# A change to a kernel

A Trainium2 kernel in raw Bass. Each change is traced through the code before it is run; then its result is given, and at the end why.

## The inputs

From the reference program:

~~~python
D_MODEL = 1024
BATCH = 1
SEQ = 256
DEPTH = 1
CHUNK = 64
EPS = 1e-6
D_CONV = D_MODEL
CONV_K = 31
SSM_EXPAND = 2
D_INNER = SSM_EXPAND * D_MODEL
SSM_HEADDIM = 64
SSM_HEADS = D_INNER // SSM_HEADDIM
SSM_GROUPS = 4
SSM_HPG = SSM_HEADS // SSM_GROUPS
SSM_STATE = 128
SSM_CONV_K = 4
N_BRANCHES = 2
IN_GLU = 2 * D_CONV
IN_Z = D_INNER
IN_XBC = D_INNER + 2 * SSM_GROUPS * SSM_STATE
IN_DT = SSM_HEADS
IN_GATE = N_BRANCHES * D_MODEL
D_IN_PROJ = IN_GLU + IN_Z + IN_XBC + IN_DT + IN_GATE
MOE_GROUPS = 8
MOE_EXPERTS_PER_GROUP = 8
N_EXPERTS = MOE_GROUPS * MOE_EXPERTS_PER_GROUP
MOE_TOP_K = 2
D_FF_EXPERT = D_MODEL // 2
MOE_BLOCK = 128
DEPTH_2 = 2
MLA_HEADS = 8
MLA_NOPE = 64
MLA_ROPE = 32
MLA_QK = MLA_NOPE + MLA_ROPE
MLA_V = 64
MLA_Q_RANK = 384
MLA_KV_RANK = 256
ROPE_BASE = 10000.0
Q_BLOCK = 128
GLA_HEADS = 4
GLA_DK = 64
GLA_DV = 128
GLA_GATE_RANK = 16
GLA_TAU = 16.0
GLA_CHUNK = 64
S5_CH = 512
S5_GROUP = 16
S5_GROUPS = S5_CH // S5_GROUP
S5_STATE = 64
def setup_inputs(seed=0):
    out = dict(first_inputs(seed))
    for name, value in second_inputs(seed + 1).items():
        if name != "x":
            out[name + "_2"] = value
    return out
def setup_inputs(seed=0):
    import zlib
    import numpy as np
    out = dict(_drawn_inputs(seed))
    spreads = {}
    factors = {'norm1_g': 7.474,
     'cv_dw_b': 8.0,
     'cv_ln_g': 8.0,
     'cv_ln_b': 8.0,
     'ssm_conv_b': 8.0,
     'd_skip': 99.575,
     'ssm_norm_g': 8.0,
     'b_grp': 8.0,
     'b_er': 7.026,
     'norm1_g_2': 2.864,
     'mla_q_norm_g_2': 8.0,
     'mla_kv_norm_g_2': 8.0,
     'mla_q_head_g_2': 8.0,
     'mla_k_head_g_2': 8.0,
     'gla_b_gate_2': 2.951,
     'gla_out_g_2': 5.898,
     's5_lam_re_2': 64.0,
     's5_lam_im_2': 16.573,
     's5_b_re_2': 31.744,
     's5_b_im_2': 31.768,
     's5_c_re_2': 32.36,
     's5_c_im_2': 32.544,
     's5_log_dt_2': 21.202,
     's5_b_glu_2': 58.622,
     'gate_b_2': 8.0,
     'norm2_g_2': 4.143}
    for name, (base, spread) in spreads.items():
        noise = np.random.default_rng([zlib.crc32(name.encode()), seed]).standard_normal(out[name].shape)
        drawn = base * np.exp(spread * noise) if base else spread * noise
        out[name] = jnp.asarray(drawn.astype(out[name].dtype))
    for name, factor in factors.items():
        out[name] = (out[name] * factor).astype(out[name].dtype)
    return out
~~~

## The kernel

This version passes the check below. Parts that the changes do not touch are left out, as marked.

~~~python
from contextlib import ExitStack
import numpy as np
import concourse.bass as bass
from concourse import mybir
F32 = mybir.dt.float32
I32 = mybir.dt.int32
U32 = mybir.dt.uint32
F32R = mybir.dt.float32r
ALU = mybir.AluOpType
ACT = mybir.ActivationFunctionType
AX = mybir.AxisListType
D = 1024
T = 256
# ... lines 14 to 20 left out
NEXP = 64
# ... lines 22 to 33 left out
CONST = [("ident", 128), ("ones", 128), ("amask", 128), ("lmask", 128), ("before", 128), ("iota", 256), ("upto", 64),
# ... lines 35 to 37 left out
    at, out = 0, {}
# ... lines 39 to 42 left out
AFTER = {
# ... lines 44 to 47 left out
    "groot": ("uc_high", 8), "gsq": ("xa", 24), "head_root": ("xt", 24), "mg_high": ("yc_high", 8), "n_high": ("z_high", 8), "hid_high": ("zg", 32),
    "at": ("centred", 8), "bc": ("col", 1), "branch": ("conv", 24), "demodulated": ("decay", 32), "fraction": ("dt", 1), "gate_in": ("gt", 4),
    "gqk": ("mod", 12), "h_mid": ("mu", 1), "h_out": ("n1_scaled", 8), "head_sum": ("pads", 2), "hid_low": ("rest", 1), "hid_sq": ("taps", 8),
    "inner": ("ut", 8), "ket": ("uc_low", 8), "latent": ("uc_unit", 8), "mg": ("weighed", 32), "mg_low": ("xdt", 8), "n_low": ("y", 16),
    "n_mid": ("yc", 8), "neg_max": ("yc_low", 8), "oa": ("yz", 16), "ob": ("z_low", 8), "oc": ("zn", 16), "outer": ("eps", 2),
}
class Line:
    def __init__(self, e, sem):
        self.e, self.sem, self.count, self.last = e, sem, {}, None
    def after(self, *results):
        for r in results:
            self.e.wait_ge(*r)
        if not results and self.last is not None:
            self.e.wait_ge(*self.last)
            self.last = None
        return self.e
    def done(self, ins, sem=None):
        sem = self.sem if sem is None else sem
        n = self.count[sem.name] = self.count.get(sem.name, 0) + 1
        ins.then_inc(sem, 1)
        self.last = (sem, n)
        return self.last
class Ring:
    def __init__(self, e, banks, named, emptied):
        self.e, self.banks, self.open, self.named, self.emptied = e, list(banks), set(), named, emptied
    def take(self, name):
        b = next(b for b in self.banks if b not in self.open)
        self.banks.remove(b)
# ... lines 76 to 81 stand in the diff
    def until(self, b, sem, n):
        self.open.discard(b)
        self.emptied[b] = (sem, n)
class Kernel:
    def __init__(self, nc, ctx, a, out):
        self.nc, self.ctx, self.a, self.out = nc, ctx, a, out
        self.sems = {}
        self.pb = [ctx.enter_context(nc.psum_tensor(f"pb{i}", [128, 512], F32)) for i in range(8)]
        self.h = self.sb("h", [128, NK, T])
        po, pn = offsets(PAR)
        co, cn = offsets(CONST)
        ro, rn = offsets(ROWS)
        self.par_t, self.const_t, self.rows_t = self.sb("par", [128, pn]), self.sb("const", [128, cn]), self.sb("rows", [128, rn])
        self.par = lambda name: self.par_t[:, po[name][0]:po[name][0] + po[name][1]]
        self.con = lambda name: self.const_t[:, co[name][0]:co[name][0] + co[name][1]]
        self.row = lambda name: self.rows_t[:, ro[name][0]:ro[name][0] + ro[name][1]]
        self.mod = self.sb("mod", [128, 48])
        self.gain = self.sb("gain", [128, 16])
        self.misc = self.sb("misc", [128, 256])
        self.tab = self.sb("tab", [128, NMORE + 4], I32)
        with ExitStack() as first:
            self.ring = first.enter_context(nc.sbuf_tensor("ring", [128, NSLOT, 4096], F32))
            self.ar = first.enter_context(nc.sbuf_tensor("ar", [128, 93, 256], F32))
        self.sb("raw", [128, 2, 4096])
        self.parts = self.sb("parts", [128, 4, 4096], F32R)
        self.act = self.sb("act", [128, 80, 256], F32R)
        self.eps = self.misc[:, 0:1]
        self.quarter = self.misc[:, 2:3]
        self.sc = self.misc[:, 8:16]
        self.held, self.bank = {}, {}
# ... lines 112 to 118 left out
    def at(self, name, n):
        return self.s(name), AFTER[name][1] + n if name in AFTER else n
# ... lines 121 to 131 left out
        return dst.rearrange("p (k n) -> p k n", k=shape[1]) if len(shape) == 3 else dst
    def turn(self, e, out, x, n=128):
        return e.transpose(out, x, self.con("ident")[0:n, 0:n])
    def group(self, e, out, pairs):
        for i, (l, r) in enumerate(pairs):
            ins = e.matmul(out, l, r, start=(i == 0), stop=(i == len(pairs) - 1))
        return ins
def w_tile(w, k0, k1, c0, c1):
    return w[128 * k0:128 * k1, c0:c1].rearrange("(k p) n -> p k n", p=128)
SQ = {"n1": 0, "y": 8, "ln": 24, "h": 32, "moe": 40, "in0": 48, "cq0": 56, "ckv0": 59, "mid0": 61, "in1": 69, "cq1": 77, "ckv1": 80,
      "mid1": 82}
ROOT = {"n1": 0, "y": 1, "ln": 5, "h": 6, "moe": 7, "in0": 8, "cq0": 9, "ckv0": 10, "mid0": 11, "in1": 12, "cq1": 13, "ckv1": 14, "mid1": 15}
SUMS = 7
def square(k, o, x, g):
    if g >= 2:
        o.e.wait_ge(*k.at("squared_sum", g - 1))
    o.done(o.after().activation(k.tiles(85 + g % 2, 1)[:, 0, :], x, ACT.Square), k.s("square"))
def square_sum(k, e, g, r, first, last):
    e.wait_ge(*k.at("square", g + 1))
    if first and r:
        e.wait_ge(*k.at("root", r))
    e.matmul(k.pb[SUMS][:, 0:T], k.con("ones"), k.tiles(85 + g % 2, 1)[:, 0, :], start=first, stop=last).then_inc(k.s("squared_sum"), 1)
def root(k, o, r, end, width):
    o.e.wait_ge(*k.at("squared_sum", end))
    if r:
        o.e.wait_ge(*k.at("inverse", r))
    o.done(o.after().activation(k.tiles(87, 1)[:, 0, :], k.pb[SUMS][:, 0:T], ACT.Sqrt, scale=1.0 / width, bias=k.eps), k.s("root"))
def inverse(k, o, r):
# ... lines 160 to 165 stand in the diff
    out = [("ada", blk) for blk in range(4)]
    for blk in range(2):
        out += [("b", blk), ("a", blk)]
    out += [("x", blk) for blk in range(6)] + [("dt", 0)]
    n = 0
    for h in range(34):
        if fills_at(h):
            if n % 4 == 0:
                out.append(("f", n // 4))
            n += 1
        if h % 4 == 0 and h < 32:
            out.append(("ada", 4 + h // 4))
    return out
LOADS = mixer_loads()
TAIL_LOADS = [("cv", 0), ("f", 7), ("cv", 1)] + [("ssm", i) for i in range(4)] + [("mix", i) for i in range(2)]
AFTER.update({f"layer_slot{i}": (f"slot{i}", 16 * len(LOADS[i::4])) for i in range(4)})
AFTER.update({f"ff_raw{i}": (f"raw{i}", 16 * len(TAIL_LOADS[i::2])) for i in range(2)})
TAIL_GROUPS = [4, 8, 10, 12, 14, 16, 20, 24]
def mixer_used(k, what, i):
    name, n = {"ada": ("ada_rows", i + 1), "b": ("mm_b", 4 * i + 4), "a": ("mm_a", 4 * i + 4), "x": ("mm_x", 4 * i + 4),
               "dt": ("mm_dt", 1), "f": ("mm_f", 4 * i + 4)}[what]
    return k.at(name, n)
def mixer_slot(k, e, what, i, shape):
    n = LOADS.index((what, i))
    e.wait_ge(*k.at(f"slot{n % 4}", 16 * (n // 4 + 1)))
    return k.slot(n % 4, shape)
def mixer_sp(k, e):
    a, w_in = k.a, k.a["w_in"]
# ... lines 194 to 196 left out
    for n, (what, i) in enumerate(LOADS):
# ... lines 198 to 200 left out
        wide = 32 if what == "dt" else 512
        w = a["w_ada"] if what == "ada" else w_in
        e.dma_start(k.slot(n % 4, [128, 8, wide]), w_tile(w, 0, 8, c0, c0 + wide)).then_inc(k.s(f"slot{n % 4}"), 16)
# ... lines 204 to 239 left out
        self.ycl, self.ych = k.act[:, 16:24, :], k.act[:, 0:8, :]
def halves(k, j, shape):
    n = shape[0] * shape[1]
    return [k.parts[:, 2 - 2 * (j % 2) + i, 0:n].rearrange("p (k n) -> p k n", k=shape[0]) for i in range(2)]
def ada_rows(k, e, ring, blk):
    w = mixer_slot(k, e, "ada", blk, [128, 8, 512])
    b = ring.take(("ada", blk))
    for i in range(2):
        for j in range(4):
            kt = 2 * j + i
            ins = e.matmul(k.pb[b][32 * j:32 * j + 32, :], k.sc[:, kt:kt + 1].to_broadcast([128, 32]), w[:, kt, :], start=(i == 0), stop=(i == 1))
    ins.then_inc(k.s("ada_rows"), 1)
    ring.until(b, *k.at("ada_row", blk + 1))
def ada_columns(k, e, ring, blk):
    b = ring.take(("mod", blk))
    e.wait_ge(*k.at("ada_row", blk + 1))
    for i in range(4):
        ins = e.matmul(k.pb[b][:, i:i + 1], k.scratch(17, 512)[:, 128 * i:128 * i + 128], k.con("first"), start=True, stop=True)
    ins.then_inc(k.s("ada_columns"), 1)
    ring.until(b, *k.at("mod", blk + 1))
def mixer_pe(k, e, emptied):
    m_ = Mix(k)
    n1, uc, xa, z = m_.n1, m_.uc, m_.xa, m_.z
    ring = Ring(e, [0, 1, 2, 3, 4, 5, 6], k.bank, emptied)
    e.wait_ge(*k.at("const", 16))
    for i in range(8):
        square_sum(k, e, i, 0, i == 0, i == 7)
    e.wait_ge(*k.at("silu_c", 1))
# ... lines 268 to 279 stand in the diff
        for i in range(4):
            b, ins = product(("b", 4 * blk + i), w, 128 * i)
            ins.then_inc(k.s("mm_b"), 1)
            ring.until(b, *k.at("sg", 4 * blk + i + 1))
        w = mixer_slot(k, e, "a", blk, [128, 8, 512])
        for i in range(4):
            b, ins = product(("a", 4 * blk + i), w, 128 * i)
            ins.then_inc(k.s("mm_a"), 1)
            ring.until(b, *k.at("ut", 4 * blk + i + 1))
    for blk in range(6):
        w = mixer_slot(k, e, "x", blk, [128, 8, 512])
        for i in range(4):
            b, ins = product(("x", 4 * blk + i), w, 128 * i)
            ins.then_inc(k.s("mm_x"), 1)
            ring.until(b, *k.at("xt", 4 * blk + i + 1))
    b, ins = product(("dt", 0), mixer_slot(k, e, "dt", 0, [128, 8, 32]), 0, 32)
# ... lines 296 to 301 stand in the diff
    ins.then_inc(k.s("dt_turned"), 1)
    ring.until(b, *k.at("col", 1))
    fills = [0]
    sums = []
    def filler():
        n = fills[0]
        if n == 32:
            return
        fills[0] += 1
        if n // 4 == 7:
            e.wait_ge(*k.at("raw1", 16))
            w = k.slot(1, [128, 8, 512])
        elif n % 4 == 0:
            w = mixer_slot(k, e, "f", n // 4, [128, 8, 512])
        else:
            w = k.slot(LOADS.index(("f", n // 4)) % 4, [128, 8, 512])
        b, ins = product(("f", n), w, 128 * (n % 4))
        ins.then_inc(k.s("mm_f"), 1)
        ring.until(b, *k.at("zg", n + 1))
    def prepare(grp):
        bm, cm = xa[:, 16 + grp, :], xa[:, 20 + grp, :]
        b = ring.take(("cb", grp))
        p = k.pb[b]
        e.wait_ge(*k.at("xa", 24))
        e.matmul(p[:, 0:256], bm[:, 0:128], cm, start=True, stop=True)
        e.matmul(p[:, 256:384], bm[:, 128:256], cm[:, 128:256], start=True, stop=True).then_inc(k.s("cb"), 1)
        ring.until(b, *k.at("gt", grp + 1))
        for tt in range(2):
# ... lines 330 to 334 left out
    def decay(h):
# ... lines 336 to 338 left out
        e.matmul(k.pb[b][:, 0:T], k.con("ident")[0:32, h:h + 1].to_broadcast([32, 128]), m_.cs, start=True, stop=True).then_inc(k.s("cs_row"), 1)
# ... lines 340 to 380 left out
    k.group(e, k.pb[b][:, 0:T], [(k.con("ones"), uc[:, m, :]) for m in range(8)]).then_inc(k.s("mean_sum"), 1)
# ... lines 382 to 453 left out
    o.done(o.after().activation(m_.ex, m_.ex, ACT.Exp, scale=-1.0))
    o.done(o.after().activation(m_.ea, k.par("alog")[0:32, :], ACT.Exp))
    o.done(o.after().activation(m_.ex, m_.ex, ACT.Ln, bias=1.0), k.s("ln1p"))
# ... lines 457 to 543 left out
def mixer_ve(k, e, o):
# ... lines 545 to 566 left out
    def run_taps(n):
        for _ in range(min(n, ready[0] - taps[0])):
# ... lines 569 to 600 left out
    for i in range(2):
        s = slice(128 * i, 128 * i + 128)
        o.done(o.after().tensor_tensor_scan(cs[:, s], k.con("ones")[0:32, :], ex[:, s], 0.0, ALU.mult, ALU.add))
# ... lines 604 to 606 left out
    def prepare(grp):
# ... lines 608 to 610 left out
        o.done(e.tensor_tensor(gtb[:, 0:128], p[:, 0:128], k.con("lmask"), ALU.mult))
        o.done(e.tensor_copy(gtb[:, 128:256], p[:, 128:256]))
        o.done(e.tensor_tensor(gtb[:, 256:384], p[:, 256:384], k.con("lmask"), ALU.mult), k.s("gt"))
        for tt in range(2):
# ... lines 615 to 710 left out
class Moe:
    def __init__(self, k):
# ... lines 713 to 715 left out
        self.at, self.f = 0, k.flat(64, 2048)
        pair = lambda n: self.new(2 * n).rearrange("p (t n) -> p t n", t=2)
        self.lg = pair(72)
        self.gm, self.em, self.em2, self.gi, self.ei, self.ei2, self.oh8, self.el, self.el2 = (pair(8) for _ in range(9))
        self.pr = pair(64)
        self.neg, self.ssum, self.gif, self.eif, self.eif2, self.dv, self.ex = (self.new(2) for _ in range(7))
        self.junk = pair(8)
        self.ef, self.wt, self.dst = (pair(2) for _ in range(3))
        self.oh, self.ppr = (self.new(256).rearrange("p (t j n) -> p t j n", t=2, j=2) for _ in range(2))
        self.asg = pair(64)
        self.cnt, self.nb, self.bend, self.bs = (self.new(1)[0:64, :] for _ in range(4))
        self.over, self.cmp, self.dg = self.new(8)[0:64, :], self.new(NMORE)[0:64, :], self.new(64)[0:64, :]
        self.pos, self.far, self.base, self.first = (pair(2) for _ in range(4))
# ... lines 729 to 739 left out
QUADS = NEXP // 4
# ... lines 741 to 746 left out
def in_pair(q):
    return q % 2 if q < QUADS else 0
def all_quads(k, e, quad):
    for q in range(QUADS):
        if q == QUADS - 1:
# ... lines 752 to 754 left out
    in_sections(k, e, quad, count, QUADS)
# ... lines 756 to 760 left out
            in_sections(k, e, quad, count, q + 1)
def moe_sp(k, e):
    a = k.a
    def used(n):
        q, r, half = n // 24, n % 24 // 8, n % 8 // 4
        return k.at("mm_13", 4 * q + 2 * r + half + 1) if r < 2 else k.at("mm_2", 2 * q + half + 1)
    def quad(q):
        if q == NEAR // 4:
            e.wait_ge(*k.at("table", 2))
        if q >= NEAR // 4:
            xs = [e.value_load(k.tab[0:1, 4 * q - NEAR + j:4 * q - NEAR + j + 1], min_val=0, max_val=NEXP - 1) for j in range(4)]
        for r, name in enumerate(("w1", "w3", "w2")):
            kt = 4 if r < 2 else 2
            for half in range(2):
                for j in range(4):
                    n = 24 * q + 8 * r + 4 * half + j
                    if n >= HALVES:
                        e.wait_ge(*used(n - HALVES))
                    elif n >= 4 and n % 4 == 0:
                        e.wait_ge(*k.at("mm_tail", 20 if n == 4 else 24))
                    w = a[name][4 * q + j:4 * q + j + 1] if q < NEAR // 4 else a[name][bass.ds(xs[j], 1)]
                    src = w.rearrange("a (p k) n -> p (a k) n", p=128)[:, kt * half:kt * half + kt, :]
                    e.dma_start(half_slot(k, n, [128, kt, 2048 // kt]), src).then_inc(k.s(f"expert{n % HALVES}"), 16)
    all_quads(k, e, quad)
def moe_pe(k, e, emptied):
    v = Moe(k)
    emptied[SUMS] = k.at("root", ROOT["h"] + 1)
    ring = Ring(e, [0, 1, 2, SUMS], k.bank, emptied)
# ... lines 789 to 794 stand in the diff
            ins = e.matmul(k.pb[lg[tt]][:, 0:72], v.n2[:, i, 128 * tt:128 * tt + 128], v.wr[:, i, :], start=(i == 0), stop=(i == 7))
    ins.then_inc(k.s("mm_rt"), 1)
    for tt in range(2):
        ring.until(lg[tt], *k.at("lg", tt + 1))
    for tt in range(2):
        for half in range(2):
            b = ring.take(("nt", 2 * tt + half))
            for i in range(4):
                ins = k.turn(e, k.pb[b][:, 128 * i:128 * i + 128], v.n2[:, 4 * half + i, 128 * tt:128 * tt + 128])
            ins.then_inc(k.s("n2_turned"), 1)
# ... lines 805 to 810 stand in the diff
        ring.until(b, *k.at("pos", tt + 1))
    more = ring.take(("count", 0))
    k.group(e, k.pb[more][0:64, 0:1], [(v.asg[:, i, :], ones[:, 0:1]) for i in range(2)]).then_inc(k.s("counted"), 1)
    def count_more(step):
        p = k.pb[more]
        e.wait_ge(*k.at("blocks", step))
        if step == 1:
            k.group(e, p[0:64, 2:3], [(k.con("upto")[0:64, :], v.nb)]).then_inc(k.s("counted"), 1)
        else:
            e.matmul(p[0:1, 4:4 + NMORE], ones[0:64, 0:1], v.cmp, start=True, stop=True)
            e.matmul(p[0:1, 4 + NMORE:5 + NMORE], v.nb, ones[0:64, 0:1], start=True, stop=True)
            e.matmul(p[:, PLACES:PLACES + 64], ones[0:64, :], v.dg, start=True, stop=True).then_inc(k.s("counted"), 1)
            ring.until(more, *k.at("dst", 2))
    def slot(n, shape):
        e.wait_ge(*k.at(f"expert{n % HALVES}", 16 * (n // HALVES + 1)))
        return half_slot(k, n, shape)
    def combine(q):
        i = in_pair(q)
# ... lines 829 to 834 stand in the diff
        for m in range(8):
            ins = e.matmul(moe_sum(k, m), v.yb[i][:, 128 * m:128 * m + 128], v.swt[i], start=(q == 0 and m % 2 == 0), stop=(q == QUADS - 1 and m % 2 == 1))
        ins.then_inc(k.s("moe_summed" if q == QUADS - 1 else "combined"), 1)
# ... lines 838 to 843 stand in the diff
            b = ring.take(("xg", 2 * q + half))
            for m in range(4):
                kt = 4 * half + m
                ins = k.group(e, k.pb[b][:, 128 * m:128 * m + 128], [(v.nt[:, tt, kt:1024:8], v.sel[i][:, tt, :]) for tt in range(2)])
            ins.then_inc(k.s("mm_xg"), 1)
            ring.until(b, *k.at("xg", 2 * q + half + 1))
        if q == 0:
            count_more(1)
        elif q < QUADS:
            combine(q - 1)
        e.wait_ge(*k.at("xg", 2 * q + 2))
        for r in range(2):
            b = ring.take(("h", 2 * q + r))
            for half in range(2):
                w = [slot(24 * q + 8 * r + 4 * half + j, [128, 4, 512]) for j in range(4)]
                for m in range(4):
                    kt = 4 * half + m
                    for j in range(4):
                        ins = e.matmul(k.pb[b][32 * j:32 * j + 32, :], v.xg[i][:, kt, 32 * j:32 * j + 32], w[j][:, m, :], start=(kt == 0), stop=(kt == 7))
                ins.then_inc(k.s("mm_13"), 1)
            if q == 0 and r == 0:
                count_more(2)
            ring.until(b, *k.at("gated" if r else "silu_h", q + 1))
            if r == 0:
                b = ring.take(("swt", q))
                e.wait_ge(*k.at("sw", q + 1))
                for tt in range(2):
                    ins = k.turn(e, k.pb[b][:, 128 * tt:128 * tt + 128], v.sw[i][:, tt, :])
                ins.then_inc(k.s("sw_turned"), 1)
                ring.until(b, *k.at("swt", q + 1))
        b = ring.take(("ht", q))
        e.wait_ge(*k.at("gated", q + 1))
        for m in range(4):
            ins = k.turn(e, k.pb[b][:, 128 * m:128 * m + 128], v.hs[i][:, m:512:4])
        ins.then_inc(k.s("h_turned"), 1)
        ring.until(b, *k.at("ht", q + 1))
# ... lines 880 to 885 stand in the diff
                for c in range(2):
                    for j in range(4):
                        ins = e.matmul(k.pb[yb[c]][32 * j:32 * j + 32, :], v.ht[i][:, kt, 32 * j:32 * j + 32], w[j][:, m, 512 * c:512 * c + 512],
                                       start=(kt == 0), stop=(kt == 3))
            ins.then_inc(k.s("mm_2"), 1)
        ring.until(yb[0], *k.at("y_low", q + 1))
        ring.until(yb[1], *k.at("y_high", q + 1))
        if q >= QUADS:
            combine(q)
    kept = {}
    all_quads(k, e, lambda q: (kept.update(emptied) if q == QUADS else None, quad(q)))
    combine(QUADS - 1)
    emptied.update(kept)
    e.wait_ge(*emptied.pop(SUMS))
    for m in range(8):
        emptied[3 + m // 2] = k.at("h_moe", m + 1)
    e.wait_ge(*k.at("root", ROOT["moe"]))
    for m in range(8):
        e.wait_ge(*k.at("square", SQ["moe"] + 2 * m + 2))
        e.matmul(k.pb[SUMS][:, :], k.con("ones"), both_squares(k, m).rearrange("p t n -> p (t n)"), start=(m == 0), stop=(m == 7)).then_inc(k.s("squared_sum"), 2)
def moe_ac(k, e, o):
    v = Moe(k)
    root(k, o, ROOT["h"], SQ["moe"], D)
    for i in range(8):
        e.wait_ge(*k.at("n2_scaled", i + 1))
        o.done(o.after().activation(v.n2[:, i, :], v.n2[:, i, :], ACT.Identity, bias=k.mod[:, 24 + i:25 + i]), k.s("n2"))
    for n in range(4):
        e.wait_ge(*k.at("n2_turned", n + 1))
        o.done(o.after().activation(v.nt[:, n // 2, 512 * (n % 2):512 * (n % 2) + 512], k.pb[k.bank["nt", n]][:, :], ACT.Copy), k.s("nt"))
    for tt in range(2):
        e.wait_ge(*k.at("neg", tt + 1))
        o.done(o.after().activation(v.junk[:, tt, :], v.lg[:, tt, 0:8], ACT.Exp, bias=v.neg[:, tt:tt + 1], accum_out=v.ssum[:, tt:tt + 1]), k.s("group_sum"))
        e.wait_ge(*k.at("dv", tt + 1))
        o.done(o.after().activation(v.ex[:, tt:tt + 1], v.dv[:, tt:tt + 1], ACT.Exp), k.s("ex"))
    def quad(q):
        i = in_pair(q)
        e.wait_ge(*k.at("mm_13", 4 * q + 2))
        if q >= 2:
            e.wait_ge(*k.at("h_turned", q - 1))
        o.done(o.after().activation(v.hs[i], k.pb[k.bank["h", 2 * q]][:, :], ACT.Silu), k.s("silu_h"))
        e.wait_ge(*k.at("sw_turned", q + 1))
        if q >= 2:
            e.wait_ge(*k.at("combined", q - 1))
        o.done(o.after().activation(v.swt[i], k.pb[k.bank["swt", q]][:, 0:256], ACT.Copy), k.s("swt"))
        e.wait_ge(*k.at("mm_2", 2 * q + 2))
        o.done(o.after().activation(v.yb[i][:, 0:512], k.pb[k.bank["yb", 2 * q]][:, :], ACT.Copy), k.s("y_low"))
    all_quads(k, e, lambda q: (o.after() if q == QUADS else None, quad(q)))
# ... lines 933 to 945 left out
def moe_ve(k, e, o):
    v = Moe(k)
    iota, lg = k.con("iota"), v.lg
# ... lines 949 to 955 left out
    both = range(2)
# ... lines 957 to 963 left out
    t = [o.done(o.after(t[tt]).tensor_scalar(v.oh8[:, tt, :], iota[:, 0:8], v.gif[:, one[tt]], None, ALU.is_equal)) for tt in both]
    t = [o.done(o.after(t[tt]).tensor_tensor(v.pr[:, tt, :].rearrange("p (g n) -> p g n", n=8), lg[:, tt, 8:72].rearrange("p (g n) -> p g n", n=8),
                                             v.oh8[:, tt, :].unsqueeze(2).to_broadcast([128, 8, 8]), ALU.mult)) for tt in both]
    for tt in both:
# ... lines 968 to 972 left out
    t = [o.done(o.after(t[tt]).tensor_scalar(v.el2[:, tt, :], iota[:, 0:8], v.eif[:, one[tt]], -3.0e38, ALU.is_equal, ALU.mult)) for tt in both]
    f = [o.done(e.scalar_tensor_tensor(v.ef[:, tt, 0:1], v.gif[:, one[tt]], 8.0, v.eif[:, one[tt]], ALU.mult, ALU.add)) for tt in both]
    t = [o.done(o.after(t[tt]).tensor_tensor(v.el2[:, tt, :], v.el2[:, tt, :], v.el[:, tt, :], ALU.add)) for tt in both]
    for tt in both:
        o.done(o.after(f[tt]).tensor_scalar(v.oh[:, tt, 0, :], iota[:, 0:64], v.ef[:, tt, 0:1], None, ALU.is_equal))
# ... lines 978 to 981 left out
    t = [o.done(o.after(t[tt]).tensor_scalar(v.oh[:, tt, 1, :], iota[:, 0:64], v.ef[:, tt, 1:2], None, ALU.is_equal)) for tt in both]
    for tt in both:
        o.done(o.after(t[tt]).tensor_tensor(v.asg[:, tt, :], v.oh[:, tt, 0, :], v.oh[:, tt, 1, :], ALU.add), k.s("asg"))
    for tt in both:
# ... lines 986 to 988 left out
    for tt in both:
# ... lines 990 to 995 left out
    for tt in both:
# ... lines 997 to 1002 left out
        for tt in both:
            o.done(o.after(t[tt]).tensor_tensor(v.wt[:, tt, 1:2], v.wt[:, tt, 0:1], v.ex[:, one[tt]], ALU.mult))
    def count_more(step):
        p = k.pb[k.bank["count", 0]]
        e.wait_ge(*k.at("counted", step + 1))
        if step == 0:
            o.done(o.after().tensor_copy(v.cnt, p[0:64, 0:1]))
            o.done(o.after().tensor_scalar(v.over, k.con("kthr")[0:64, :], v.cnt, None, ALU.is_lt))
            o.done(o.after().tensor_reduce(v.nb, v.over, AX.X, ALU.add), k.s("blocks"))
        elif step == 1:
            o.done(o.after().tensor_copy(v.bend, p[0:64, 2:3]))
            o.done(o.after().tensor_scalar(v.cmp, iota[0:64, 0:NMORE], v.bend, None, ALU.is_ge))
            o.done(o.after().tensor_scalar(v.bs, v.bend, v.nb, float(BLKROWS), ALU.subtract, ALU.mult))
            o.done(o.after().tensor_scalar(v.bs, v.bs, k.con("shift")[0:64, :], None, ALU.add))
            o.done(o.after().tensor_scalar(v.dg, k.con("ident")[0:64, 0:64], v.bs, None, ALU.mult), k.s("blocks"))
# ... lines 1018 to 1029 left out
    def quad(q):
# ... lines 1031 to 1035 left out
        t = [[o.done(e.tensor_scalar(v.eq[:, tt, j, :], iota[:, 0:128], 128.0 * q, place[:, tt, j:j + 1], ALU.add, ALU.is_equal)) for j in both] for tt in both]
        for tt in both:
# ... lines 1038 to 1054 left out
        for tt in both:
# ... lines 1056 to 1068 left out
    all_quads(k, e, lambda q: (o.after() if q == QUADS else None, quad(q)))
# ... lines 1070 to 1076 left out
    o.done(o.after().tensor_tensor(summed, k.pb[SUMS][:, T:2 * T], inv, ALU.mult))
# ... lines 1078 to 1094 left out
def emptied(name, l):
# ... lines 1096 to 1099 left out
def after_unit(k, e, l, name):
    sem, n = emptied(name, l)
    e.wait_ge(*k.at(sem, n))
class Units:
    def __init__(self, parts):
        self.parts, self.n = parts, 0
    def more(self, count=1):
        for _ in range(count):
            if self.n < FRONT or self.late:
                self.n += next(self.parts, 0)
# ... lines 1110 to 1113 left out
def weave(units, mla, s5, decays, gla):
    tracks = [s5]
    def side(steps, tiles):
        for _ in range(steps):
            for track in tracks:
                next(track, None)
# ... lines 1120 to 1127 left out
    tracks.pop()
    for _ in decays:
# ... lines 1130 to 1133 left out
    for _ in s5:
# ... lines 1135 to 1159 left out
        self.at = k.scratch(17, 512).rearrange("p (b n) -> p b n", b=2)
# ... lines 1161 to 1191 left out
class Slots:
    def __init__(self, k, l):
        self.k, self.l, self.at, self.count = k, l, 0, [0] * 4
        self.free = [None] * 4
    def load(self, e, name, shape, src):
        i = next(j % 4 for j in range(self.at, self.at + 4) if self.free[j % 4] != "held")
        self.at = i + 1
# ... lines 1199 to 1210 left out
    for i, (name, cols, at, n, on) in enumerate(UNITS):
# ... lines 1212 to 1217 left out
def layer_sp(k, e, l, slots):
# ... lines 1219 to 1259 left out
    for br, (name, _) in enumerate(BRANCHES):
# ... lines 1261 to 1277 left out
    for tt in range(2):
        yield 1, 1
        for i in range(2):
            yield 1, 1
            yield 1, 1
    yield "projected"
    yield "decays"
    for step in range(4):
        yield 2, 1
        yield 1, 1
def gla_steps():
    yield 2, 2
    yield 2, 1
    yield 2, 1
    yield 2, 1
    yield 2, 1
    yield 8, 4
def layer_pe(k, e, l, emptied_by):
    v = Layer(k, l)
    n = v.n
    ring, s5_ring, mla_ring = (Ring(e, banks, k.bank, emptied_by) for banks in ([0, 1], [2, 3], [5, 6, 7]))
    def landed(name, shape):
        i, count = k.held[l, name]
        e.wait_ge(*k.at(f"layer_slot{i}", count))
        return k.slot(i, shape)
    def unit_parts():
        for i, (name, cols, at, wide, on) in enumerate(UNITS):
            if cols:
# ... lines 1306 to 1311 stand in the diff
                ins = k.group(e, k.pb[b][:, 0:wide], [(n[:, j, ts], w[:, j, at:at + wide]) for j in range(8)])
            else:
                ins = k.group(e, k.pb[b][0:wide, 0:T], [(w[:, j, at:at + wide], n[:, j, :]) for j in range(8)])
            ins.then_inc(k.s("mm_unit"), 1)
            sem, count = emptied(name, l)
            ring.until(b, *k.at(sem, count))
            yield 1
    units = Units(unit_parts())
    def mla():
        for key, x in ((f"cq{l}", 3), (f"ckv{l}", 2)):
            for i in range(x):
                square_sum(k, e, SQ[key] + i, ROOT[key], i == 0, i == x - 1)
        emptied_by[SUMS] = k.at("root", ROOT[f"ckv{l}"] + 1)
        yield 1, 2
        wq, wk = landed("wq", [128, 3, 768]), landed("wk", [128, 2, 1024])
        e.wait_ge(*k.at("latent", 5 * l + 5))
        for tt in range(2):
            ts = slice(128 * tt, 128 * tt + 128)
            for hb in range(2):
                at = 4 * l + 2 * tt + hb
                b = mla_ring.take(("q", at))
                k.group(e, k.pb[b][:, 0:384], [(v.cq[:, j, ts], wq[:, j, 384 * hb:384 * hb + 384]) for j in range(3)]).then_inc(k.s("mm_q"), 1)
                mla_ring.until(b, *k.at("qm", at + 1))
                b = mla_ring.take(("kv", at))
                k.group(e, k.pb[b][:, :], [(v.ckv[:, j, ts], wk[:, j, 512 * hb:512 * hb + 512]) for j in range(2)]).then_inc(k.s("mm_kv"), 1)
                mla_ring.until(b, *k.at("v", at + 1))
# ... lines 1338 to 1343 stand in the diff
                    b = mla_ring.take(("qkt", at))
                    for j in range(4):
                        ins = k.turn(e, k.pb[b][0:96, 128 * j:128 * j + 128], x[:, 4 * hb + j, :])
                    ins.then_inc(k.s("mm_turn"), 1)
                    mla_ring.until(b, *k.at("qkt", at + 1))
                yield 1, 1
        yield "decays"
        e.wait_ge(*k.at("qkt", 8 * l + 8))
        for step in range(4):
            tt, hb = divmod(step, 2)
            nk, ts = 128 * (tt + 1), slice(128 * tt, 128 * tt + 128)
            for j2 in range(2):
                at = 8 * l + 2 * step + j2
                b = mla_ring.take(("score", at))
                for j in range(2):
                    h = 4 * hb + 2 * j2 + j
                    ins = e.matmul(k.pb[b][:, 256 * j:256 * j + nk], v.qt[0:96, h, ts], v.kt[0:96, h, 0:nk], start=True, stop=True)
                ins.then_inc(k.s("mm_s"), 1)
                mla_ring.until(b, *k.at("scored", at + 1))
            yield 2, 1
            ob = mla_ring.take(("o", 4 * l + step))
            e.wait_ge(*k.at("prob", 4 * l + step + 1))
            for kt in range(tt + 1):
                at = prob_turned(l, step, kt)
                b = mla_ring.take(("pt", at))
                for j in range(4):
                    ins = k.turn(e, k.pb[b][:, 128 * j:128 * j + 128], v.sc[step % 2][:, j, 128 * kt:128 * kt + 128])
                ins.then_inc(k.s("mm_pt"), 1)
# ... lines 1372 to 1379 left out
    def decays():
# ... lines 1381 to 1383 left out
        for i in range(2):
            if i or l:
                e.wait_ge(*k.at("gate_in", 2 * l + i))
# ... lines 1387 to 1390 left out
    def gla():
# ... lines 1392 to 1406 left out
        for tt in range(2):
# ... lines 1408 to 1424 left out
            mla_ring.until(b, *k.at("st", l + 1))
        ib = [mla_ring.take(("ib", 2 * l + i)) for i in range(2)]
        e.wait_ge(*k.at("at", 2 * l + 2))
        for h in range(4):
            i = h // 2
            for c in range(4):
                sp, tt = 64 * (c % 2), c // 2
                ins = e.matmul(k.pb[ib[c % 2]][:, 64 * (2 * h + tt):64 * (2 * h + tt) + 64], v.gv[sp:sp + 64, tt, 128 * h:128 * h + 128],
                               v.at[sp:sp + 64, h % 2, 64 * (2 * i + tt):64 * (2 * i + tt) + 64], start=True, stop=True)
        ins.then_inc(k.s("mm_inner"), 1)
        for i in range(2):
            mla_ring.until(ib[i], *k.at("inner", 2 * l + i + 1))
        eb = [mla_ring.take(("eb", 2 * l + i)) for i in range(2)]
        e.wait_ge(*k.at("st", l + 1))
        for h in range(4):
            i, hp = h // 2, 64 * (h % 2)
            for c in range(1, 4):
                ins = e.matmul(k.pb[eb[h % 2]][:, 64 * (4 * i + c):64 * (4 * i + c) + 64], v.st[hp:hp + 64, i, c - 1, :],
                               v.gqt[hp:hp + 64, i, 64 * c:64 * c + 64], start=True, stop=True)
        ins.then_inc(k.s("mm_outer"), 1)
        for i in range(2):
            mla_ring.until(eb[i], *k.at("outer", 2 * l + i + 1))
        yield 2, 1
        for i in range(2):
            b = mla_ring.take(("gss", 2 * l + i))
            e.wait_ge(*k.at("gsq", 2 * l + i + 1))
            e.matmul(k.pb[b][:, :], k.con("ones"), v.gsq[:, 2 * i:2 * i + 2, :].rearrange("p h n -> p (h n)"), start=True, stop=True).then_inc(k.s("gss"), 1)
            mla_ring.until(b, *k.at("groot", 2 * l + i + 1))
# ... lines 1453 to 1458 stand in the diff
            for i in range(2):
                ins = e.matmul(k.pb[b][:, 256 * i:256 * i + 256], v.bt[i][r0:r0 + 32, c, :], v.su[r0:r0 + 32, c, :], start=True, stop=True)
            s5_ring.until(b, *k.at("demodulated", 16 * l + 2 * u + q + 1))
        ins.then_inc(k.s("mm_in"), 1)
    def s5():
        for _ in range(5):
            yield
        units.upto("su3")
        after_unit(k, e, l, "su3")
        e.wait_ge(*k.at("s5_bc", 320 * (l + 1)))
        inputs(0)
        for u in range(8):
            if u < 7:
                yield
                inputs(u + 1)
            yield
# ... lines 1475 to 1480 stand in the diff
                for j, (z, i) in enumerate(((v.pr, 0), (v.pi, 0), (v.sx, 1), (v.sy, 1))):
                    ins = e.matmul(k.pb[4][r0:r0 + 32, 0:T], v.ct[i][:, 2 * u + q, :], z[:, q, :], start=(j == 0), stop=(j == 3))
            ins.then_inc(k.s("mm_out"), 1)
        w = landed("glu", [128, 4, 512])
        e.wait_ge(*k.at("gelu", 4 * l + 4))
        for m in range(4):
            b = ring.take(("glu", 4 * l + m))
            k.group(e, k.pb[b][:, 0:T], [(w[:, i, 128 * m:128 * m + 128], v.oc[:, i, :]) for i in range(4)]).then_inc(k.s("mm_glu"), 1)
            ring.until(b, *k.at("glu", 4 * l + m + 1))
    weave(units, mla(), s5(), decays(), gla())
    units.late = True
    emptied_by[4] = k.at("s5_y", 4 * l + 4)
    wide = Ring(e, [0, 1, 2, 3, 4, 5, 6], k.bank, emptied_by)
    ring = wide
    for br, (name, x) in enumerate(zip([b[0] for b in BRANCHES], (v.oa, v.ob, v.oc))):
        w = landed(name, [128, 4, 1024])
        e.wait_ge(*k.at(("oa", "ob", "oc")[br], (4 * l + 4, 2 * l + 2, l + 1)[br]))
        for m in range(8):
            at = 24 * l + 8 * br + m
            b = wide.take(("branch", at))
            k.group(e, k.pb[b][:, 0:T], [(w[:, i, 128 * m:128 * m + 128], x[:, i, :]) for i in range(4)]).then_inc(k.s("mm_branch"), 1)
            wide.until(b, *k.at("branch", at + 1))
        if br == 1:
            units.more(8)
    def halved_product(b, j, i, x, first, last, late=None, late_from=0):
        wl, wh = halves(k, j, [8, 512])
        c0 = 128 * i
        for kt in range(8):
            xl, xh = x(kt)
            if late:
                e.wait_ge(*k.at(late, late_from + kt + 1))
            e.matmul(k.pb[b][:, 0:T], wh[:, kt, c0:c0 + 128], xh, start=(first and kt == 0), stop=False)
            e.matmul(k.pb[b][:, 0:T], wl[:, kt, c0:c0 + 128], xh, start=False, stop=False)
            ins = e.matmul(k.pb[b][:, 0:T], wh[:, kt, c0:c0 + 128], xl, start=False, stop=(last and kt == 7))
# ... lines 1515 to 1520 stand in the diff
            b = wide.take(("ff", 72 * l + m))
            if j < 2:
                halved_product(b, j, i, lambda kt: (v.mgl[:, kt, :], v.mgh[:, kt, :]), True, True, "mg_low", 8 * l)
                wide.until(b, *k.at("h_mid", 8 * l + m + 1))
                if m >= 2:
                    square_sum(k, e, mid + m - 2, ROOT[f"mid{l}"], m == 2, False)
                if m == 7:
                    square_sum(k, e, mid + 6, ROOT[f"mid{l}"], False, False)
                    square_sum(k, e, mid + 7, ROOT[f"mid{l}"], False, True)
            else:
                halved_product(b, j, i, lambda kt: (v.nl[:, kt, :], v.nh[:, kt, :]), True, True, "n_low", 8 * l)
                wide.until(b, *k.at("relu", 32 * l + m - 7))
    for half in range(2):
        bs = [wide.take(("ff2", 8 * l + 4 * half + i)) for i in range(4)]
        for kb in range(4):
            j = 10 + 4 * half + kb
            e.wait_ge(*k.at("ff_low", 2 * (NSPLIT * l + j + 1)))
            e.wait_ge(*k.at("hid_low", 32 * l + 8 * kb + 8))
            for i in range(4):
                halved_product(bs[i], j, i, lambda kt: (v.low[8 * kb + kt], v.high[8 * kb + kt]), kb == 0, kb == 3)
                if kb == 3:
                    m = 4 * half + i
                    wide.until(bs[i], *k.at("h_out", 8 * l + m + 1))
                    if l == 0 and m >= 2:
                        square_sum(k, e, SQ["in1"] + m - 2, ROOT["in1"], m == 2, False)
    if l == 0:
        for m in (6, 7):
            square_sum(k, e, SQ["in1"] + m, ROOT["in1"], False, m == 7)
    else:
        for n in range(4):
            b = wide.take(("out", n))
# ... lines 1552 to 1581 left out
def layer_ac(k, e, o, l):
# ... lines 1583 to 1586 left out
    def unit_parts():
        for i, (name, cols, at, wide, on) in enumerate(UNITS):
# ... lines 1589 to 1601 left out
    def mla():
        for x, wide, key, width in ((v.cq, 3, f"cq{l}", 384), (v.ckv, 2, f"ckv{l}", 256)):
            for i in range(wide):
                square(k, o, x[:, i, :], SQ[key] + i)
            root(k, o, ROOT[key], SQ[key] + wide, width)
        yield 1, 2
        for tt in range(2):
# ... lines 1609 to 1629 left out
    def decays():
        units.upto("lr")
        yield
        e.wait_ge(*k.at("gate_in", 2 * l + 2))
        o.done(o.after().activation(v.x, v.bc, ACT.Abs))
        o.done(o.after().activation(v.x, v.x, ACT.Exp, scale=-1.0))
        o.done(o.after().activation(v.x, v.x, ACT.Ln, bias=1.0), k.s("gate_ln"))
# ... lines 1637 to 1662 left out
    def table(u):
# ... lines 1664 to 1667 left out
        for q in range(2):
            o.done(e.activation(s[:, q, :], k.con("iota"), ACT.Identity, scale=v.p["ph"][:, 2 * u + q:2 * u + q + 1]), k.s("angle"))
        e.wait_ge(*k.at("fraction", 8 * l + u + 1))
        t = o.done(e.activation(c, s, ACT.Abs))
        o.done(o.after(t).activation(s, s, ACT.Sin, scale=6.283185))
# ... lines 1673 to 1742 left out
def layer_ve(k, e, o, l):
# ... lines 1744 to 1749 left out
    def unit_parts():
        for i, (name, cols, at, wide, on) in enumerate(UNITS):
            if on == "ve":
                e.wait_ge(*k.at("mm_unit", NUNIT * l + i + 1))
                to, _ = unit_place(v, name)
                acc = k.pb[k.bank["unit", l, i]]
                o.done(e.tensor_copy(to, acc[0:16, 0:T] if name == "lr" else acc[:, 0:wide]), k.s("unit_ve"))
            yield 1
    units = Units(unit_parts())
    def mla():
        for x, wide, key, g, last in ((v.cq, 3, f"cq{l}", f"qng{l}", "cq2"), (v.ckv, 2, f"ckv{l}", f"kvg{l}", "ckv1")):
# ... lines 1761 to 1763 left out
            for i in range(wide):
                o.done(e.scalar_tensor_tensor(x[:, i, :], x[:, i, :], k.par(g)[:, i:i + 1], inv, ALU.mult, ALU.mult), k.s("latent"))
        yield 1, 2
        for tt in range(2):
# ... lines 1768 to 1779 left out
            for i, (x, g) in enumerate(((v.qm, f"qhg{l}"), (v.km, f"khg{l}"))):
# ... lines 1781 to 1789 left out
                cos, sin = (k.con(c)[:, 16 * tt:16 * tt + 16].unsqueeze(1).to_broadcast([128, 8, 16]) for c in ("cos", "sin"))
# ... lines 1791 to 1801 left out
        am = k.con("amask").unsqueeze(1).to_broadcast([128, 2, 128])
# ... lines 1803 to 1833 left out
    def decays():
        units.upto("lr")
        for i in range(2):
            e.wait_ge(*k.at("mm_gate", 2 * l + i + 1))
            o.done(o.after().tensor_scalar(v.bc[:, i, :], k.pb[4][:, 256:512], k.par(f"glab{l}")[:, i:i + 1], None, ALU.add), k.s("gate_in"))
# ... lines 1839 to 1844 left out
        for i in range(2):
            for c in range(4):
# ... lines 1847 to 1849 left out
                o.done(e.tensor_tensor_scan(v.bc[:, i, s], k.con("ones")[:, 0:64], v.x[:, i, s], 0.0, ALU.mult, ALU.add),
                       k.s("bc") if (i, c) == (1, 3) else None)
    def gla():
# ... lines 1853 to 1865 left out
        for b in range(2):
            o.done(o.after().tensor_tensor(v.at[:, b, :].rearrange("p (s n) -> p s n", s=4), k.pb[k.bank["ga", 2 * l + b]][:, 0:256].rearrange("p (s n) -> p s n", s=4),
                                           k.con("m64").unsqueeze(1).to_broadcast([128, 4, 64]), ALU.mult), k.s("at"))
# ... lines 1869 to 1911 left out
    def s5():
# ... lines 1913 to 1951 left out
        wide = [b.rearrange("p q n -> p (q n)").rearrange("p (s n) -> p s n", s=16) for b in (pr, pi, x)]
        tt_(wide[0], ct[1], cib, ALU.mult)
        tt_(wide[1], ct[0], cib, ALU.mult)
        tt_(wide[2], ct[1], crb, ALU.mult)
        tt_(ct[0], ct[0], crb, ALU.mult)
        tt_(ct[0], ct[0], wide[0], ALU.subtract)
        stt_(ct[1], wide[1], -1.0, wide[2], ALU.mult, ALU.subtract, k.s("s5_c"))
# ... lines 1959 to 2085 left out
def build(nc, a, out):
    with ExitStack() as ctx:
        k = Kernel(nc, ctx, a, out)
        with nc.Block() as block:
            @block.sync
            def _(e):
# ... lines 2092 to 2094 left out
                e.wait_ge(*k.at("mm_2", 2 * QUADS))
# ... lines 2096 to 2099 left out
            def _(e):
                emptied_by = {}
                mixer_pe(k, e, emptied_by)
                moe_pe(k, e, emptied_by)
                layer_pe(k, e, 0, emptied_by)
                layer_pe(k, e, 1, emptied_by)
            @block.vector
            def _(e):
# ... lines 2108 to 2113 left out
            def _(e):
# ... lines 2115 to 2120 left out
            def _(e):
# ... lines 2122 to 2126 left out
def lay_out(i):
# ... lines 2128 to 2146 left out
    table = np.zeros((128, sum(w for _, w in PAR)), np.float32)
    for name, (at, width) in offsets(PAR)[0].items():
        table[:cols[name].shape[0], at:at + width] = cols[name]
    line = np.zeros((1, sum(w for _, w in ROWS)), np.float32)
    for name, (at, width) in offsets(ROWS)[0].items():
# ... lines 2152 to 2160 left out
def constants():
# ... lines 2162 to 2167 left out
    made = {"ident": p == q, "ones": np.ones((128, 128)), "amask": np.where(q <= p, 0.0, -3.0e38), "lmask": q >= p,
            "before": p < q, "iota": np.broadcast_to(np.arange(256), (128, 256)), "upto": (p <= q)[:, 0:64],
            "first": p % 32 == 0, "m64": q[:, 0:64] >= p % 64,
            "kthr": np.arange(8) * BLKROWS + 65536.0 * ((p < NEAR) & (q[:, 0:8] == 0)), "shift": BLKROWS * (NEAR - (p < NEAR)), "cos": np.cos(ang), "sin": np.sin(ang)}
    return np.ascontiguousarray(np.concatenate([made[n] for n, _ in CONST], axis=1).astype(np.float32))
# ... lines 2173 to 2187 left out
~~~

## The check

Each version is built for the chip and then run in the instruction-level simulator with its race detector on. The run must end, and the outputs must be finite and agree with the reference within bounds. A version can fail by a data race, a semaphore race, a deadlock, NaN or inf, wrong values, a read of memory that it has not written, or a refusal by the build. The simulator fills memory that was never written with NaN and refuses most reads of bytes that still belong to an earlier tile.

## Change 1, to the kernel above

~~~diff
--- before.py
+++ after.py
@@ -76,6 +76,11 @@
         self.banks.append(b)
         self.open.add(b)
         self.named[name] = b
+        if b in self.emptied:
+            self.e.wait_ge(*self.emptied.pop(b))
+        return b
+    def spare(self):
+        b = next(b for b in self.banks if b not in self.open)
         if b in self.emptied:
             self.e.wait_ge(*self.emptied.pop(b))
         return b
@@ -160,6 +165,9 @@
     o.e.wait_ge(*k.at("root", r + 1))
     o.done(o.after().reciprocal(k.tiles(88, 1)[:, 0, :], k.tiles(87, 1)[:, 0, :]), k.s("inverse"))
     return k.tiles(88, 1)[:, 0, :]
+def idle(k, e, n, b):
+    for _ in range(n):
+        e.matmul(k.pb[b][:, 256:512], k.con("ones"), k.con("iota"), start=False, stop=False)
 def fills_at(h):
     return h % 4 != 3
 def mixer_loads():
@@ -268,12 +276,14 @@
     ada_rows(k, e, ring, 0)
     for blk in range(4):
         if blk < 3:
+            idle(k, e, 8, SUMS)
             ada_rows(k, e, ring, blk + 1)
         ada_columns(k, e, ring, blk)
     rhs = [n1[:, i, :] for i in range(8)]
     def product(name, w, c0, cols=128):
         b = ring.take(name)
         return b, k.group(e, k.pb[b][0:cols, 0:T], [(w[:, i, c0:c0 + cols], rhs[i]) for i in range(8)])
+    idle(k, e, 14, SUMS)
     e.wait_ge(*k.at("n1", 8))
     for blk in range(2):
         w = mixer_slot(k, e, "b", blk, [128, 8, 512])
@@ -296,6 +306,7 @@
     ins.then_inc(k.s("mm_dt"), 1)
     ring.until(b, *k.at("dt", 1))
     b = ring.take(("col", 0))
+    idle(k, e, 24, SUMS)
     e.wait_ge(*k.at("rest", 1))
     for i, x in enumerate((m_.dt[:, 0:128], m_.dt[:, 128:256], m_.cs[:, 0:128], m_.cs[:, 128:256], m_.rest)):
         ins = k.turn(e, k.pb[b][:, 32 * i:32 * i + 32], x, 32)
@@ -789,6 +800,8 @@
     ones = k.con("ones")
     e.wait_ge(*k.at("w_rt", 16))
     lg = [ring.take(("lg", tt)) for tt in range(2)]
+    e.wait_ge(*emptied[3])
+    idle(k, e, 16, 3)
     for i in range(8):
         e.wait_ge(*k.at("n2", i + 1))
         for tt in range(2):
@@ -805,6 +818,8 @@
             ring.until(b, *k.at("nt", 2 * tt + half + 1))
     for tt in range(2):
         b = ring.take(("place", tt))
+        if tt == 0:
+            idle(k, e, 10, 3)
         e.wait_ge(*k.at("asg", tt + 1))
         pairs = [(k.con("before"), v.asg[:, tt, :])] + [(ones, v.asg[:, 0, :])] * tt
         k.group(e, k.pb[b][:, 0:64], pairs).then_inc(k.s("place"), 1)
@@ -829,6 +844,8 @@
         if q == 0:
             for b in range(3, 7):
                 e.wait_ge(*emptied.pop(b))
+        if q == QUADS - 1:
+            idle(k, e, 14, ring.spare())
         e.wait_ge(*k.at("swt", q + 1))
         e.wait_ge(*k.at("y_low", q + 1))
         e.wait_ge(*k.at("y_high", q + 1))
@@ -838,6 +855,7 @@
     def quad(q):
         i = in_pair(q)
         if q == 0:
+            idle(k, e, 8, 3)
             e.wait_ge(*k.at("nt", 4))
         e.wait_ge(*k.at("sel", q + 1))
         for half in range(2):
@@ -880,6 +898,8 @@
         e.wait_ge(*k.at("ht", q + 1))
         yb = [ring.take(("yb", 2 * q + c)) for c in range(2)]
         for half in range(2):
+            if q == QUADS - 1:
+                idle(k, e, 16, ring.spare())
             w = [slot(24 * q + 16 + 4 * half + j, [128, 2, 1024]) for j in range(4)]
             for m in range(2):
                 kt = 2 * half + m
@@ -1306,6 +1326,8 @@
                 w = landed(name, [128, 8, cols[1] - cols[0]])
             b = ring.take(("unit", l, i))
             if i == 0:
+                e.wait_ge(*emptied_by[4])
+                idle(k, e, 36, 4)
                 e.wait_ge(*k.at("n_in", 8 * l + 8))
             if name[:-1] in ("kpe", "gv"):
                 ts = slice(128 * int(name[-1]), 128 * int(name[-1]) + 128)
@@ -1338,6 +1360,7 @@
             yield 1, 1
             for i, x in enumerate((v.qm, v.km)):
                 yield 1, 1
+                idle(k, e, (24, 8, 16, 26)[2 * tt + i], 4)
                 e.wait_ge(*k.at("roped", 4 * l + 2 * tt + i + 1))
                 for hb in range(2):
                     at = 8 * l + 4 * tt + 2 * i + hb
@@ -1453,6 +1476,9 @@
         yield 8, 4
     def inputs(u):
         c = u // 2
+        if u >= 4:
+            e.wait_ge(*k.at("gate_in", 2 * l + 2))
+            idle(k, e, 9, 4)
         for q in range(2):
             b = s5_ring.take(("s5_in", 16 * l + 2 * u + q))
             r0 = 32 * (2 * (u % 2) + q)
@@ -1475,6 +1501,8 @@
             yield
             if u % 2 == 0 and (u or l):
                 e.wait_ge(*k.at("s5_y", 4 * l + u // 2))
+            if u == 7:
+                idle(k, e, 26, 4)
             e.wait_ge(*k.at("scanned", 8 * l + u + 1))
             for q in range(2):
                 r0 = 32 * (2 * (u % 2) + q)
@@ -1515,6 +1543,8 @@
         ins.then_inc(k.s("mm_ff"), 1)
     mid = SQ[f"mid{l}"]
     for j in range(10):
+        if j == 2:
+            idle(k, e, 26, SUMS)
         e.wait_ge(*k.at("ff_low", 2 * (NSPLIT * l + j + 1)))
         for i in range(4):
             m = 4 * j + i
~~~

### Trace

1. Hunks in diff order.
 - `Ring.spare`: picks the first closed bank, pops and waits its `emptied` entry; no rotation, no opening.
 - `idle`: n matmuls of `ones` by `iota` into columns 256:512 of a bank, `start=False`, no increment.
 - `mixer_pe`: idles on SUMS (bank 7) before `ada_rows`, before the `n1` wait, before the `rest` wait.
 - `moe_pe`: wait on `emptied[3]`, then idles on bank 3 (16, later 10, later 8).
 - `combine`: at q = QUADS-1, 14 idles on `ring.spare()`.
 - `quad`: at q = QUADS-1, 16 idles on `ring.spare()` in each half of the w2 part.
 - `unit_parts`: wait on `emptied_by[4]`, 36 idles on bank 4.
 - `mla`: idles on bank 4 before each `roped` wait.
 - `inputs` for u >= 4: `gate_in` wait, 9 idles on bank 4; `s5` at u = 7: 26 on bank 4.
 - FF loop at j = 2: 26 idles on SUMS.

2. Operands. `k.con("ones")` is [128,128], `k.con("iota")` is [128,256], both F32 in SBUF; output [128,256] F32 is 1 KiB, inside one 2 KiB bank. The matmul is legal, and both constants arrive before `e.wait_ge(*k.at("const", 16))` passes. No space is added.

3. Does `start=False` leave bad data for a later group? The Trainium skill (PSUM) says that such a matmul overwrites where the bit is clear and adds where it is set. Row sums of ones by iota are at most 128·255 = 32640 each, so a few dozen additions stay finite. Later groups printed on these banks begin with `start=True`, which clears the bits over the bank: `combine(0)` does so at m even in banks 3 to 6, `square_sum` does with `first`. The idles on SUMS come after `last=True`, never inside an open sum. This value concern closes.

4. Mixer, bank 7: the eight `square_sum` calls finish, then ACT's `root(n1)` reads `k.pb[SUMS][:, 0:T]`. PE waits `silu_c` 1, runs `ada_rows(0)`, then the first idles. Whether `silu_c` follows that root on ACT stands in unprinted lines (382 to 453), so an overlap here cannot be decided. The third group of idles runs after `n1` 8, which depends on that root, and is ordered.

5. MoE, bank 3. `e.wait_ge(*emptied[3])` names the last reader of the mixer's bank 3. The mixer ring rotates 0 to 6, so an entry is expected there; `combine(0)` still expects to pop bank 3, and the new line does not pop. All three idle groups on bank 3 precede `combine(0)`, which is called from q = 1. These are closed by program order on PE and that wait.

6. `spare` in `quad(QUADS-1)`. QUADS = 64 // 4 = 16, so q = 15. The ring is [0, 1, 2, 7]. A quad takes eight times: xg, xg, h, swt, h, ht, yb, yb, that is banks A B C D A B C D in the steady state. With C and D open as `yb`, spare yields A, whose entry is `gated` 16, set by the second `h`. PE has already waited `gated` 16 before the `ht` turns, so the wait passes; the second half finds no entry. No loop forms here. One side effect: `emptied` now lacks A.

7. `spare` in `combine(15)`. When is this call issued? In `quad`, `combine(q - 1)` runs for 1 <= q < 16, hence up to 14, and `if q >= QUADS: combine(q)` covers extra quads only. `combine(QUADS - 1)` stands after `all_quads(...)`. So at build time every extra quad has already been traced before this call.

8. What does `emptied` hold then? `kept.update(emptied)` is a snapshot taken as q == QUADS starts. The extra quads go on to call `ring.take` and `ring.until`, which write the same dictionary. `emptied.update(kept)` is the line after `combine(QUADS - 1)`. Therefore inside `combine(15)` the dictionary still carries entries from the last extra quad.
   With last extra quad number L >= 16: xg sets A and B, h sets C, swt D, the second h sets A to `("gated", L + 1)`, ht sets B to `ht` L+1, yb sets C and D to `y_low` and `y_high` L+1. Every bank of the ring is set again in that quad, so whichever one heads the list, its count is L+1.
   `spare` emits `e.wait_ge(*self.emptied.pop(b))`, a wait for a count of at least 17 on PE.

9. Can that count fail to arrive? The extra quads go through `in_sections(k, e, quad, count, ...)` with a count; the bodies are left out, yet printed lines treat them as optional: sync waits only `mm_2` at `2 * QUADS`, and `kept` restores the entries from before the extras for later takes. `gated`, `ht`, `y_low` and `y_high` of quad L are raised by engines only inside quad L. Extra blocks exist only for experts with more rows than a block, and the last extra quad runs only when nearly the whole allowance is used. With 256 tokens and two picks each, there are 512 rows over 64 experts, a mean of 8; filling every extra block is most unlikely.
   Then `gated` stops below L+1 while PE waits for it. PE never issues `combine(15)`, never raises `moe_summed`, and the readers of `h_moe` never start. Nothing on another engine can advance `gated`, because the section was skipped. That is a hang.

10. Step 6's missing bank A has a second consequence: `emptied.update(kept)` cannot restore it, so A would keep an extra quad's entry, or none after the pop. If A is 7, `emptied.pop(SUMS)` depends on it. Which bank is A depends on rotations while `more` is open; the wait of step 8 comes first on the queue anyway.

11. Layers, after the hang. At j = 2, PE has just issued the last `square_sum` of mid; ACT's `root` then reads bank 7 columns 0:256 while 26 idles write columns 256:512, with no wait on `root`. The Trainium skill (PSUM) says that disjoint columns of one bank and quadrant still collide between engines. Likewise `inputs(7)` writes bank 4 after `mm_out` of u = 5 without awaiting `s5_y`. These two look like bank conflicts, but later in the run than step 8. The wait on `emptied_by[4]` has an entry: `h_moe` 4 for layer 0, a ring entry for layer 1.

12. Weighing. The stale wait in `combine(15)` holds on every schedule where the last extra quad is skipped, and comes before the layers' conflicts. Only the mixer's idles against root(n1) could be met earlier, and their order is unprinted. The forecast is a hang, with a bank conflict as the runner-up.

Verdict before the run: it deadlocks (chance of passing: 7 in 100).

### Result

The version failed with a data race.

~~~text
PsumBankConflict: PSUM bank conflict (core 0): Activation READ(pb7) and the earlier PE WRITE(pb7) both use PSUM bank 7, partitions 0-31, and nothing orders them: the earlier instruction is PE instruction #17 and engine Activation is only synchronized with PE instructions through #8.
Prior Instruction I-2526 :  PE Matmult out=[dt.float32@pb7_set+256:[[512, 128], [1, 256]]] in=[dt.float32@const_set+640:[[1098, 128], [1, 256]], dt.float32@const_set+128:[[1098, 128], [1, 128]]] start_tensor_calc=False stop_tensor_calc=False tile_size=(128, 128) tile_position=(0, 0) 
Current Instruction I-19433 : ACT Activation wait:S[s_square]>=8 out=[dt.float32@ar_set+22272:[[23808, 128], [1, 256]]] in=[dt.float32@pb7_set:[[512, 128], [1, 256]], dt.float32@misc_set:[[256, 128], [1, 1]], 0.0009765625, 0] func=ActivationFunctionType.Sqrt  update:S[s_root]++1
~~~

## Trying a fix

Step 4 left this pair undecided. PE instruction #17 is the first idle matmul: eight `square_sum` matmuls, eight in `ada_rows(0)`, then `idle(k, e, 8, SUMS)`. ACT, ordered with PE only through #8, runs root(n1) on bank 7. Its wait, square >= 8, is `Line.last`, so the root directly follows the squares and needs nothing later from PE; PE can await root 1 there. The same slip shows on bank 7 at j = 2 and on bank 4 in `inputs(7)`. There the next ring bank serves: its wait is due before PE's next instruction anyway. For u = 7, `scanned` already implies it. `spare` must keep its entry, and `kept` must be restored before `combine(QUADS - 1)`, or steps 8 to 10 hang.

~~~diff
--- before.py
+++ after.py
@@ -83,5 +83,5 @@
         b = next(b for b in self.banks if b not in self.open)
         if b in self.emptied:
-            self.e.wait_ge(*self.emptied.pop(b))
+            self.e.wait_ge(*self.emptied[b])
         return b
     def until(self, b, sem, n):
@@ -275,4 +275,5 @@
     e.wait_ge(*k.at("silu_c", 1))
     ada_rows(k, e, ring, 0)
+    e.wait_ge(*k.at("root", ROOT["n1"] + 1))
     for blk in range(4):
         if blk < 3:
@@ -915,6 +916,6 @@
     kept = {}
     all_quads(k, e, lambda q: (kept.update(emptied) if q == QUADS else None, quad(q)))
+    emptied.update(kept)
     combine(QUADS - 1)
-    emptied.update(kept)
     e.wait_ge(*emptied.pop(SUMS))
     for m in range(8):
@@ -1361,5 +1362,5 @@
             for i, x in enumerate((v.qm, v.km)):
                 yield 1, 1
-                idle(k, e, (24, 8, 16, 26)[2 * tt + i], 4)
+                idle(k, e, (24, 8, 16, 26)[2 * tt + i], mla_ring.spare())
                 e.wait_ge(*k.at("roped", 4 * l + 2 * tt + i + 1))
                 for hb in range(2):
@@ -1478,6 +1479,5 @@
         c = u // 2
         if u >= 4:
-            e.wait_ge(*k.at("gate_in", 2 * l + 2))
-            idle(k, e, 9, 4)
+            idle(k, e, 9, s5_ring.spare())
         for q in range(2):
             b = s5_ring.take(("s5_in", 16 * l + 2 * u + q))
@@ -1503,5 +1503,5 @@
                 e.wait_ge(*k.at("s5_y", 4 * l + u // 2))
             if u == 7:
-                idle(k, e, 26, 4)
+                idle(k, e, 26, s5_ring.spare())
             e.wait_ge(*k.at("scanned", 8 * l + u + 1))
             for q in range(2):
@@ -1545,5 +1545,5 @@
     for j in range(10):
         if j == 2:
-            idle(k, e, 26, SUMS)
+            idle(k, e, 26, wide.spare())
         e.wait_ge(*k.at("ff_low", 2 * (NSPLIT * l + j + 1)))
         for i in range(4):
~~~

Root 1 now precedes every mixer idle on bank 7. The moved layer idles write ring banks whose readers PE has awaited, and later groups start with a clear. The restored entries ask for counts that quad 15 reaches, and an extra quad that runs is awaited inside itself. The remaining risks are the entry of bank 3, idle matmuls on bank 4 before the first unit, and weaving in left-out lines. A pass is more likely than not. Chance of passing: 72 in 100.

The patched version stopped with an error in the simulator.

~~~text
RuntimeError: I-2527: start=False matmul into pb7 outside an open accumulation group in that PSUM bank (none started, already stopped, or the data belongs to another group): missing start=True?
~~~

### A second try, on top of the first

The run shows no bank conflict before this stop, which comes at one of the first idle matmuls; the first patch fell short because it kept the flags of `idle`. I-2527 is a `start=False` matmul into pb7, where the mixer's group ended with the eighth `square_sum`, whose `last` is true. `idle` passes `start=False, stop=False`, so it never opens a group, and step 3 judged only the values. The same line serves every other bank, all idle outside open groups. The repair has each idle matmul form a closed group of its own with `start=True, stop=True`. A bare start without stop would leave a group open. The clear touches bits, and columns 256:512 hold nothing still read: the banks are SUMS after root 1, bank 3 before `combine(0)`, bank 4 after its entry, and closed ring banks.

~~~diff
--- before.py
+++ after.py
@@ -168,5 +168,5 @@
 def idle(k, e, n, b):
     for _ in range(n):
-        e.matmul(k.pb[b][:, 256:512], k.con("ones"), k.con("iota"), start=False, stop=False)
+        e.matmul(k.pb[b][:, 256:512], k.con("ones"), k.con("iota"), start=True, stop=True)
 def fills_at(h):
     return h % 4 != 3
~~~

Each idle matmul now opens and closes its own group and overwrites, so it needs no prior data or bits. The long sums in banks 3 to 6 begin only after the idles on bank 3, and no spare bank has an open group, so no partial sum loses its bits. The run stopped early before, so the later waits, the extra quads and the layer idles remain untested; a conflict through a left-out line is the main risk. Chance of passing: 77 in 100.

The patched version passed the check.

The passing run confirms both repairs together, not each hunk, and the patched version was not run on a chip. The patch cures the race and gives up the overlap of the first idles with root(n1). "`spare` must keep its entry" is too strong: emptying `emptied` before `emptied.update(kept)` would also do, since `gated` 16 was already awaited. The hang rests on left-out lines.

## Why change 1 failed

The rule comes from the message and from the Trainium skill's PSUM page alike: two engines on one bank and quadrant collide, disjoint columns included. Before the change, bank 7 was protected because a later sum starts only after `e.wait_ge(*k.at("root", r))` in `square_sum`; `idle` went round that wait.

The second run showed a second rule at work here: the simulator refused this `start=False` matmul, which lay outside an open accumulation group. By the skill's account of the written bits, such a matmul adds or overwrites on a chip, and no printed line reads the fillers' results, so that refusal points to no wrong value here. The flags of the second try therefore only meet the simulator's rule, while the wait on root 1 in the first try removes the fault of the first run.

A chip would be harmed by the first fault when the two engines overlap in time: the skill gives error status 1004 and wrong data in colliding reads.

The trace in hindsight. Step 4 stood at the fault and left it: "an overlap here cannot be decided". That remark was true of the printed lines, since a `silu_c` raised after the root would have ordered the idles; the message shows that it does not. Step 12 saw that these idles could be met earlier and still put the hang first, so the verdict named a deadlock where a race came.

Step 2 called the matmul legal and step 3 closed the `start=False` question by value alone; the second run refused that very flag. Step 11 applied the right rule to the j = 2 idles and to `inputs(7)`, and ranked them behind the hang. Neither pair was run unmended; the patched version moves them to `wide.spare()` and `s5_ring.spare()`.

Steps 7 to 10 found a stale entry in `combine(QUADS - 1)`. No run met it: the race came first, and the patched version restores `kept` before that call, which does not prove the hang. Step 9's "most unlikely" rests on a mean of 8 rows per expert, not on the routing of these inputs.

To carry over. When filler matmuls are aimed at a PSUM bank whose sums another engine reads, find what orders the first filler after that read: a PE wait on the reader's semaphore, or on a result that follows the read, as `n1` 8 follows root(n1). Other columns of the same bank and quadrant give no protection. Check the flags too: the simulator can refuse a `start=False` filler outside an open accumulation group, as it did here, and a `start=True` filler must not clear the written bits of a sum still open in that bank and quadrant.
